# A change to a kernel

A Trainium2 kernel in raw Bass. Each change is traced through the code before it is run; then its result is given, and at the end why.

## The inputs

From the reference program:

~~~python
D_MODEL = 1024
BATCH = 1
SEQ = 256
DEPTH = 2
DEC_BATCH = 1
DEC_SEQ = 512
PAST_LEN = 128
N_MIXERS = 2
D_FF = 2816
FFN_RESIDUAL_WEIGHT = 0.5
CONV_WIDTH = 31
CONV_HALF = CONV_WIDTH // 2
N_HEADS = 8
QK_NOPE_DIM = 128
QK_ROPE_DIM = 64
V_HEAD_DIM = 128
Q_LORA_RANK = 384
KV_LORA_RANK = 256
ROPE_THETA = 10000.0
Q_BLOCK = 128
NORM_EPS = 1e-6
kernel_name = 'hybrid_conformer_mla_encoder'
_drawn_inputs = setup_inputs
def setup_inputs(seed: int = 0) -> dict:
    key = jax.random.key(seed)
    ks = iter(jax.random.split(key, 64))
    def w(shape, fan_in):
        return jax.random.normal(next(ks), shape, jnp.float32) * fan_in ** -0.5
    def g(n):
        return 1.0 + 0.01 * jax.random.normal(next(ks), (n,), jnp.float32)
    def b(n):
        return 0.01 * jax.random.normal(next(ks), (n,), jnp.float32)
    p = {}
    p['x_prompt'] = jax.random.normal(next(ks), (BATCH, SEQ, D_MODEL), jnp.float32)
    p['x_sample'] = jax.random.normal(next(ks), (DEC_BATCH, DEC_SEQ, D_MODEL), jnp.float32)
    def add_ffn(prefix):
        p[prefix + '_pre_g'] = g(D_MODEL)
        p[prefix + '_w_gate'] = w((D_MODEL, D_FF), D_MODEL)
        p[prefix + '_w_up'] = w((D_MODEL, D_FF), D_MODEL)
        p[prefix + '_w_down'] = w((D_FF, D_MODEL), D_FF)
        p[prefix + '_post_g'] = g(D_MODEL)
    add_ffn('l0_ffn1')
    p['l0_mix_pre_g'] = g(D_MODEL)
    p['l0_conv_w_pw1'] = w((D_MODEL, 2 * D_MODEL), D_MODEL)
    p['l0_conv_b_pw1'] = b(2 * D_MODEL)
    p['l0_conv_w_dw'] = w((CONV_WIDTH, D_MODEL), CONV_WIDTH)
    p['l0_conv_b_dw'] = b(D_MODEL)
    p['l0_conv_ln_g'] = g(D_MODEL)
    p['l0_conv_ln_b'] = b(D_MODEL)
    p['l0_conv_w_pw2'] = w((D_MODEL, D_MODEL), D_MODEL)
    p['l0_conv_b_pw2'] = b(D_MODEL)
    p['l0_mix_post_g'] = g(D_MODEL)
    add_ffn('l0_ffn2')
    add_ffn('l1_ffn1')
    p['l1_mix_pre_g'] = g(D_MODEL)
    p['l1_mla_w_dq'] = w((D_MODEL, Q_LORA_RANK), D_MODEL)
    p['l1_mla_q_norm_g'] = g(Q_LORA_RANK)
    p['l1_mla_w_uq'] = w((Q_LORA_RANK, N_HEADS * (QK_NOPE_DIM + QK_ROPE_DIM)), Q_LORA_RANK)
    p['l1_mla_w_dkv'] = w((D_MODEL, KV_LORA_RANK + QK_ROPE_DIM), D_MODEL)
    p['l1_mla_kv_norm_g'] = g(KV_LORA_RANK)
    p['l1_mla_w_uk'] = w((KV_LORA_RANK, N_HEADS * QK_NOPE_DIM), KV_LORA_RANK)
    p['l1_mla_w_uv'] = w((KV_LORA_RANK, N_HEADS * V_HEAD_DIM), KV_LORA_RANK)
    p['l1_mla_w_o'] = w((N_HEADS * V_HEAD_DIM, D_MODEL), N_HEADS * V_HEAD_DIM)
    p['l1_mix_post_g'] = g(D_MODEL)
    add_ffn('l1_ffn2')
    return p
def setup_inputs(seed=0):
    import zlib
    import numpy as np
    out = dict(_drawn_inputs(seed))
    spreads = {}
    factors = {'l0_ffn1_pre_g': 7.749,
     'l0_ffn1_post_g': 8.0,
     'l0_mix_pre_g': 7.321,
     'l0_conv_b_pw1': 4.33,
     'l0_conv_ln_g': 5.233,
     'l0_conv_ln_b': 4.063,
     'l0_mix_post_g': 7.168,
     'l0_ffn2_pre_g': 8.0,
     'l0_ffn2_post_g': 8.0,
     'l1_ffn1_pre_g': 8.0,
     'l1_ffn1_post_g': 8.0,
     'l1_mix_pre_g': 8.0,
     'l1_mla_q_norm_g': 8.0,
     'l1_mla_kv_norm_g': 8.0,
     'l1_mix_post_g': 64.0,
     'l1_ffn2_pre_g': 64.0,
     'l1_ffn2_post_g': 64.0,
     'l0_conv_b_dw': 4.219,
     'l0_conv_b_pw2': 3.575}
    for name, (base, spread) in spreads.items():
        noise = np.random.default_rng([zlib.crc32(name.encode()), seed]).standard_normal(out[name].shape)
        drawn = base * np.exp(spread * noise) if base else spread * noise
        out[name] = __import__('jax').numpy.asarray(drawn.astype(out[name].dtype))
    for name, factor in factors.items():
        out[name] = (out[name] * factor).astype(out[name].dtype)
    return out
~~~

## The kernel

This version passes the check below. Parts that the changes do not touch are left out, as marked.

~~~python
from contextlib import ExitStack
import concourse.bass as bass
from concourse import mybir
F32 = mybir.dt.float32
F32R = mybir.dt.float32r
I32 = mybir.dt.int32
ALU = mybir.AluOpType
ACT = mybir.ActivationFunctionType
AX_X = mybir.AxisListType.X
P = 128
D_MODEL = 1024
KT = D_MODEL // P
D_FF = 2816
PROMPT, SAMPLE = 256, 512
TOK = PROMPT + SAMPLE
TILES = TOK // P
HALF = TOK // 2
WIDE = 512
EPS = 1e-6
SUBS = ("ffn", "conv", "ffn", "ffn", "mla", "ffn")
CHUNKS = D_FF // P
FFN_BLOCKS = ((0, 3), (3, 3), (6, 4), (10, 4), (14, 4), (18, 4))
ROW_BLOCKS = ((0, 4), (4, 4))
TAPS = 31
PE_TAPS = 9
DVE_TAPS = TAPS - PE_TAPS
PAD = TAPS // 2
SEG = PROMPT + 2 * PAD
PADDED = SEG + SAMPLE + 2 * PAD
CONV_OUT = PADDED - 2 * PAD
CIN_SLOTS = 4
HEADS = 8
NOPE, ROPE, VDIM = 128, 64, 128
Q_RANK, KV_RANK = 384, 256
QT, KVT = Q_RANK // P, KV_RANK // P
LAT = QT + KVT + 1
KV_COLS = KV_RANK + ROPE
PAIRS = HEADS // 2
SCALE = float(NOPE + ROPE) ** -0.5
KEYS = SAMPLE // P
QK = 6 * HEADS
SEED = float(0x5F3759DF - (1 << 31))
ROOT_GAIN = 1024.0 / 27.0
def square_scale(count, factor=1.0):
    return ROOT_GAIN / factor / float(count) ** 0.5
def root_eps(factor=1.0):
    return EPS * (ROOT_GAIN / factor) ** 2
def factor(b):
    return 0.5 if SUBS[b] == "ffn" else 1.0
RING = 8
FIRST_SLOT = {0: 2, 1: 4, 2: 4, 3: 6, 5: 0}
MLA_SLOTS = (0, 1, 2, 3, 4, 5, 6, 7, 0, 1, 2, 3, 0, 1, 2, 3, 0, 1, 2, 4, 5, 6, 7)
DQ, LATENT_W = 0, 4
QN_UNIT, KV_UNIT = (3, 9, 11, 13), (8, 10, 12, 14)
UNIT0, SLOT = [], []
# ... lines 56 to 61 left out
UNITS = len(SLOT)
LOADS = [SLOT[:u + 1].count(SLOT[u]) for u in range(UNITS)]
def blocks(b):
    return FFN_BLOCKS if SUBS[b] == "ffn" else ROW_BLOCKS
def column_unit(b, c):
    if SUBS[b] == "conv":
        return UNIT0[b] + 2 * c
    c0 = max(s for s, _ in FFN_BLOCKS if s <= c)
    return UNIT0[b] + 3 * c0 + 2 * (c - c0)
def row_unit(b, c):
    if SUBS[b] == "conv":
        return UNIT0[b] + 2 * KT + c
    if SUBS[b] == "mla":
        return UNIT0[b] + 15 + c
    c0, n = max(s for s in FFN_BLOCKS if s[0] <= c)
    return UNIT0[b] + 3 * c0 + 2 * n + (c - c0)
VEC = {}
# ... lines 79 to 82 left out
VECS = _col
PRE_ROW, POST_ROW, PW2_ROW, Q_ROW, KV_ROW, ROWS = 0, 6, 12, 13, 14, 15
LAST_BANKS = (4, 5, 0, 1, 4, 5, 0, 1, 2, 3, 4, 5)
def out_bank(last, j):
    return LAST_BANKS[j] if last else 4 + j % 2
Q_KEYS = [(0, PROMPT) if t < 2 else (PROMPT, SAMPLE) for t in range(TILES)]
class Plan:
    def __init__(self):
        self.steps = []
        self.q = {}
        self.d = {}
        self.lat, self.lat_turn = {}, {}
        self.up_start, self.up_end, self.out_start, self.out_end = [], [], [], []
        self.freed = {}
        self.clock = 0.0
        self.free_at = {}
        self.split = 0
    def add(self, us, *step):
        self.steps.append(step)
        self.clock += us
    def free(self, unit, *event):
        self.freed[unit] = event
        self.free_at[unit] = self.clock
# ... lines 106 to 119 left out
def before(u):
    return max(i for i in range(u) if SLOT[i] == SLOT[u])
def plan():
    s = Plan()
    def up(b, c, half, middle=None):
        q = s.q[b, c, half]
        s.weights(until=column_unit(b, c) + 1)
        for part in range(2):
            s.add(4.15, "up", b, c, half, part, q)
            if part == 0 and middle is not None:
                s.add(0, *middle)
            if part == 1 and half == 1:
                for g in range(2):
                    s.free(column_unit(b, c) + g, "up", q + 1)
            s.weights()
    def number_ups(b, order):
        for c, half in order:
            s.q[b, c, half] = len(s.q)
    def down(b, n, t, h):
        c0, nc = blocks(b)[n]
        d = len(s.d)
        s.d[b, n, t, h] = d
        s.weights(until=row_unit(b, c0 + nc - 1))
        s.add(0.68 * nc, "down", b, n, t, h, d)
        if t == TILES - 1 and h == 1:
            for c in range(c0, c0 + nc):
                s.free(row_unit(b, c), "out", d + 1)
        s.weights()
# ... lines 148 to 160 left out
    def turn(b, t):
        s.add(0.9, "turn", b, t)
    def opening(b, order):
        for i, (c, half) in enumerate(order):
            up(b, c, half, ("pre", b, 5) if b > 0 and i == 0 else None)
            s.add(0, "take" if SUBS[b] == "ffn" else "glu", b, c, half, s.q[b, c, half])
            if i == 0:
                turn(b, 3)
            if i == 1:
                turn(b, 4)
                turn(b, 5)
    for b, kind in enumerate(SUBS):
# ... lines 173 to 240 left out
            def lat_turn(which, t):
                s.lat_turn[which, t] = len(s.lat_turn)
                s.add(0.35, "lat_turn", which, t)
            def latent(which):
                t = next(q_parts if which == "q" else kv_parts)
                s.lat[which, t] = len(s.lat)
                s.add(4.15 if which == "q" else 3.5, "latent", which, t, s.lat[which, t])
                if (which, t) == ("q", 5):
                    for i in range(3):
                        s.free(UNIT0[b] + i, "latent", s.lat["q", 5] + 1)
                s.weights()
# ... lines 252 to 315 left out
def trunk(nc, x_in, weights, vectors, rows, rope_in, ident_in, y_out):
    work = plan()
    with ExitStack() as ctx:
        place, spot = [(nc.sbuf_base + 31) // 32 * 32], {}
        def sbuf(name, shape, dt=F32):
            size = 4
            for n in shape[1:]:
                size *= n
            spot[name] = place[0]
            place[0] += (size + 31) // 32 * 32
            return nc.alloc_sbuf_tensor_at(name, shape, dt, offset=spot[name])
        def over(name, shape, offset, dt=F32):
            return nc.alloc_sbuf_tensor_at(name, shape, dt, offset=offset)
        def sem(name):
            return ctx.enter_context(nc.semaphore(name))
        x = sbuf("x", [P, TILES, D_MODEL])
        xn = sbuf("xn", [P, 2, KT, TOK], F32R)
        y = sbuf("y", [P, TILES, D_MODEL])
        hid = sbuf("hid", [P, 2, 4, TOK], F32R)
        w_hi = sbuf("w_hi", [P, RING, D_MODEL], F32R)
        w_stage = sbuf("w_stage", [P, RING, D_MODEL])
        w_lo = over("w_lo", [P, RING, D_MODEL], spot["w_stage"], F32R)
        g_pre = sbuf("g_pre", [P, D_MODEL])
        g_post = sbuf("g_post", [P, D_MODEL])
        act_out = sbuf("act_out", [P, 2, WIDE])
        junk = sbuf("junk", [P, D_MODEL])
        ident = sbuf("ident", [P, P])
        vec = sbuf("vec", [P, VECS])
        rope = sbuf("rope", [P, TILES, 2, ROPE])
        stat = sbuf("stat", [P, 2, TILES, 8])
        bn = sbuf("bn", [P, TILES, 12])
        soft = sbuf("soft", [P, 4, 3])
        spare = (place[0] + 31) // 32 * 32
        room = nc.sbuf_usable_end - spare
        cin = over("cin", [P, CIN_SLOTS, D_MODEL], spot["y"])
        co = over("co", [P, KT, TOK], spot["hid"])
        cacc = over("cacc", [P, 2, CONV_OUT], spare)
        tap_w = over("tap_w", [P, 2, PE_TAPS, P], spare + (2 * CONV_OUT * 4 + 31) // 32 * 32)
        xh = over("xh", [P, 2, D_MODEL], spare)
        zs = over("zs", [P, 2, KT, P], spare + 2 * D_MODEL * 4)
        lat_tok = over("lat_tok", [P, TILES, Q_RANK + KV_RANK], spare)
        lat = over("lat", [P, 2, LAT, TOK], spot["y"], F32R)
        lat_g = over("lat_g", [P, Q_RANK + KV_RANK], spot["hid"] + 4 * TOK * 4)
        qn = over("qn", [P, 2, 2, TOK], spot["hid"] + 4 * TOK * 4, F32R)
        kn = over("kn", [P, 2, 2, TOK], spot["w_hi"] + 4 * D_MODEL * 4, F32R)
        val = over("val", [P, 2, 2, TILES, VDIM], spot["w_stage"] + 4 * D_MODEL * 4, F32R)
        qr3 = [over("qr3_hi", [P, TOK], spot["g_pre"], F32R), over("qr3_lo", [P, TOK], spot["junk"], F32R)]
        probs = over("probs", [P, 3, SAMPLE], spare)
        pt = [[over("pt0_hi", [P, KEYS, 2 * P], spot["w_hi"] + 7 * D_MODEL * 4, F32R),
               over("pt0_lo", [P, KEYS, 2 * P], spot["w_stage"] + 7 * D_MODEL * 4, F32R)],
              [over("pt1_hi", [P, KEYS, 2 * P], spare + 3 * SAMPLE * 4, F32R),
               over("pt1_lo", [P, KEYS, 2 * P], spare + 3 * SAMPLE * 4 + KEYS * 2 * P * 4, F32R)]]
        assert room >= max(2 * CONV_OUT * 4 + 2 * PE_TAPS * P * 4 + 32, 4 * D_MODEL * 4,
                           TILES * (Q_RANK + KV_RANK) * 4, 3 * SAMPLE * 4 + 2 * KEYS * 2 * P * 4), room
        ps = ctx.enter_context(nc.psum_tensor("ps", [P, 8, WIDE], F32))
        x_loaded = [sem(f"x_loaded{t}") for t in range(TILES)]
        vec_loaded, ident_loaded, rope_loaded = sem("vec_loaded"), sem("ident_loaded"), sem("rope_loaded")
        pre_loaded, post_loaded, lat_g_loaded = sem("pre_loaded"), sem("post_loaded"), sem("lat_g_loaded")
        w_loaded = [sem(f"w_loaded{s}") for s in range(RING)]
        w_rounded, w_split = sem("w_rounded"), sem("w_split")
        up_full, act_done, prod_done, h_hi, up_done = (
            sem(n) for n in ("up_full", "act_done", "prod_done", "h_hi", "up_done"))
        out_full, y_done, y_sq, t_ready, x_done, x_sq = (
            sem(n) for n in ("out_full", "y_done", "y_sq", "t_ready", "x_done", "x_sq"))
        xn_ready, turn_full, turn_hi, turn_done = (
            sem(n) for n in ("xn_ready", "turn_full", "turn_hi", "turn_done"))
        newton = sem("newton")
        pads, tap_w_ready, taps_full, tap_done, chains_done, conv_done = (
            sem(n) for n in ("pads", "tap_w_ready", "taps_full", "tap_done", "chains_done", "conv_done"))
        ln_full, ln_stat, ln_xh, ln_back, ln_act, ln_hi, ln_done = (
            sem(n) for n in ("ln_full", "ln_stat", "ln_xh", "ln_back", "ln_act", "ln_hi", "ln_done"))
        lat_full, lat_sq, rope_part, lat_done = (
            sem(n) for n in ("lat_full", "lat_sq", "rope_part", "lat_done"))
        lat_turn_full, lat_hi, lat_turned = sem("lat_turn_full"), sem("lat_hi"), sem("lat_turned")
        rq_full, rq_done, rq_turn_full, qr_hi, qr_done = (
            sem(n) for n in ("rq_full", "rq_done", "rq_turn_full", "qr_hi", "qr_done"))
        proj_full, proj_hi, proj_done = sem("proj_full"), sem("proj_hi"), sem("proj_done")
        s_full, s_max, s_nmax, s_exp, s_inv, p_done = (
            sem(n) for n in ("s_full", "s_max", "s_nmax", "s_exp", "s_inv", "p_done"))
        pt_full, pt_hi, pt_done = sem("pt_full"), sem("pt_hi"), sem("pt_done")
        pv_full, o_hi, o_done, stored = sem("pv_full"), sem("o_hi"), sem("o_done"), sem("stored")
        def cols(half):
            return slice(half * HALF, (half + 1) * HALF)
        def toks(t):
            return slice(t * P, (t + 1) * P)
        def half_row(h):
            return slice(h * WIDE, (h + 1) * WIDE)
        def v(name, k):
            return vec[:, VEC[name] + k:VEC[name] + k + 1]
        def norm_no(b, t):
            return b * TILES + t
        key_tok = [act_out.rearrange("p a n -> p (a n)")[:, t * P:(t + 1) * P] for t in range(TILES)]
        key_tmp = [act_out.rearrange("p a n -> p (a n)")[:, (TILES + i) * P:(TILES + i + 1) * P] for i in range(2)]
        def ffn_no(b, q):
            return q - 2 * KT * (b > 1)
        def qr(p, i, rows_, cols_):
            return xn[rows_, i, 2 * p + 3, cols_] if p < 3 else qr3[i][rows_, cols_]
        LN_BANKS = (0, 2, 6)
        block = ctx.enter_context(nc.Block())
        @block.sync
        def _(sp):
            def row(to, n, loaded):
                sp.dma_start(to, rows[n:n + 1, :].broadcast_to([P, D_MODEL])).then_inc(loaded, 16)
            def load(u):
                sp.dma_start(w_stage[:, SLOT[u], :], weights[u]).then_inc(w_loaded[SLOT[u]], 16)
            def load_x(t):
                sp.dma_start(x[:, t, :], x_in[toks(t), :]).then_inc(x_loaded[t], 16)
            load_x(0)
            row(g_pre[:, :], PRE_ROW, pre_loaded)
            sp.dma_start(ident[:, :], ident_in).then_inc(ident_loaded, 16)
            load_x(1)
            load_x(2)
            load(0)
            load(1)
            load_x(3)
            load(2)
            load(3)
            load_x(4)
# ... lines 434 to 441 left out
            for u in range(RING, UNITS):
                for b, kind in enumerate(SUBS):
                    middle = UNIT0[b] + (KV_UNIT[1] if kind == "mla" else 9)
                    if u == middle and b > 0:
                        sp.wait_ge(t_ready, TILES * b)
                        row(g_post[:, :], POST_ROW + b, post_loaded)
                    if u == middle and kind != "mla" and b + 1 < len(SUBS):
                        sp.wait_ge(xn_ready, TILES * (b + 1))
                        row(g_pre[:, :], PW2_ROW if kind == "conv" else PRE_ROW + b + 1, pre_loaded)
                if u == UNIT0[2]:
                    sp.wait_ge(y_done, work.out_start[1] + 2 * TILES)
                    row(g_pre[:, :], PRE_ROW + 2, pre_loaded)
                if u == UNIT0[4] + LATENT_W:
                    sp.wait_ge(out_full, work.out_end[3])
                    sp.dma_start(lat_g[:, 0:Q_RANK], rows[Q_ROW:Q_ROW + 1, 0:Q_RANK].broadcast_to([P, Q_RANK])
                                 ).then_inc(lat_g_loaded, 16)
                    sp.dma_start(lat_g[:, Q_RANK:], rows[KV_ROW:KV_ROW + 1, 0:KV_RANK].broadcast_to([P, KV_RANK])
                                 ).then_inc(lat_g_loaded, 16)
                what, n = work.freed[before(u)]
                if what == "up":
                    sp.wait_ge(up_full, n)
                elif what == "out":
                    sp.wait_ge(out_full, n)
                elif what == "latent":
                    sp.wait_ge(lat_full, n)
                elif what == "proj":
                    sp.wait_ge(proj_full, n)
                else:
                    sp.wait_ge(pv_full, n)
                if u == row_unit(4, 4):
                    row(g_pre[:, :], PRE_ROW + 5, pre_loaded)
                load(u)
            for t in range(TILES):
                sp.wait_ge(x_done, norm_no(5, t) + 1)
                sp.dma_start(y_out[toks(t), :], x[:, t, :]).then_inc(stored, 16)
            sp.wait_ge(stored, 16 * TILES)
        @block.gpsimd
        def _(pool):
            for kind, *at in work.steps:
                if kind == "split":
                    u, = at
                    s = SLOT[u]
                    pool.wait_ge(w_rounded, u + 1)
                    pool.tensor_tensor(w_lo[:, s, :], w_stage[:, s, :], w_hi[:, s, :].bitcast(F32),
                                       ALU.subtract).then_inc(w_split, 1)
                elif kind == "post":
                    b, t = at
                    pool.wait_ge(t_ready, norm_no(b, t) + 1)
                    pool.tensor_tensor(x[:, t, :], x[:, t, :], y[:, t, :], ALU.add).then_inc(x_done, 1)
                elif kind == "back":
                    t, = at
                    pool.wait_ge(ln_hi, t + 1)
                    pool.tensor_tensor(xn[:, 1, :, toks(t)], zs[:, t % 2, :, :], xn[:, 0, :, toks(t)].bitcast(F32),
                                       ALU.subtract).then_inc(ln_done, 1)
        @block.tensor
        def _(pe):
            def mm3(out, a, m, start, stop):
                pe.matmul(out, a[0], m[0], start=start, stop=False)
                pe.matmul(out, a[0], m[1], start=False, stop=False)
                return pe.matmul(out, a[1], m[0], start=False, stop=stop)
            def both(t, k, c):
                return [t[:, i, k, c] for i in range(2)]
            def unit(u, c0, n):
                return [t[:, SLOT[u], c0:c0 + n] for t in (w_hi, w_lo)]
            def flat(s0, s1, c0, n):
                return [t[:, s0:s1, :].rearrange("p a n -> p (a n)")[:, c0:c0 + n] for t in (w_hi, w_lo)]
            def up(b, c, half, part, q):
                bank, u, r = 2 * (q % 2), column_unit(b, c), q - work.up_start[b]
                if part == 0:
                    pe.wait_ge(w_split, u + 2)
                    pe.wait_ge(turn_done, 2 * norm_no(b, 3 * half + 3))
                    if r < 2:
# ... lines 514 to 517 left out
                for k in range(4 * part, 4 * part + 4):
                    for g in range(2):
                        mm = mm3(ps[:, bank + g, 0:HALF], unit(u + g, k * P, P), both(xn, k, cols(half)),
                                 k == 0, k == KT - 1)
                if part == 1:
                    mm.then_inc(up_full, 1)
            def down(b, n, t, h, d):
# ... lines 525 to 527 left out
                if j == 0:
                    pe.wait_ge(w_split, row_unit(b, c0 + nc_ - 1) + 1)
                if SUBS[b] == "ffn":
                    if j in (0, TILES):
# ... lines 532 to 550 left out
            def turn(b, t):
                no = norm_no(b, t)
                pe.wait_ge(xn_ready, no + 1)
                for i in range(2):
                    if no > 0:
                        pe.wait_ge(turn_done, 2 * (no - 1) + i + 1)
                    for k in range(4):
                        mm = pe.transpose(ps[:, 6 + i, k * P:(k + 1) * P],
                                          y[:, t, (4 * i + k) * P:(4 * i + k + 1) * P], ident[:, :])
                    mm.then_inc(turn_full, 1)
# ... lines 561 to 576 left out
            def stats(t):
                base = LN_BANKS[t % 3]
                pe.wait_ge(conv_done, KT)
                if t >= 3:
                    pe.wait_ge(ln_act, t - 2)
                for k in range(KT):
                    mm = pe.transpose(ps[:, base + k // 4, k % 4 * P:(k % 4 + 1) * P], co[:, k, toks(t)], ident[:, :])
                mm.then_inc(ln_full, 1)
            def back(t):
                base = LN_BANKS[t % 3]
                pe.wait_ge(ln_xh, t + 1)
                for k in range(KT):
                    mm = pe.transpose(ps[:, base + k // 4, k % 4 * P:(k % 4 + 1) * P],
                                      xh[:, t % 2, k * P:(k + 1) * P], ident[:, :])
                mm.then_inc(ln_back, 1)
            def latent(which, t, i):
                pe.wait_ge(turn_done, 2 * norm_no(4, t + 1))
                pe.wait_ge(w_split, UNIT0[4] + (3 if which == "q" else 7))
                if i < 4:
                    pe.wait_ge(y_done, work.out_end[3] - 5 + i)
                else:
                    pe.wait_ge(lat_done, i - 3)
                n = Q_RANK if which == "q" else KV_COLS
                for k in range(KT):
                    w = flat(0, 3, k * n, n) if which == "q" else flat(4, 8, k * n, n)
                    mm = mm3(ps[:, i % 4, 0:n], both(xn, k, toks(t)), w, k == 0, k == KT - 1)
                mm.then_inc(lat_full, 1)
            def lat_turn(which, t):
                pe.wait_ge(lat_done, work.lat[which, t] + 1)
                if t == 0:
                    pe.wait_ge(y_done, work.out_end[3])
                else:
                    pe.wait_ge(lat_turned, work.lat_turn[which, t - 1] + 1)
                bank, c0 = (4, 0) if which == "q" else (5, Q_RANK)
                for k in range(3):
                    src = key_tok[t] if c0 + k * P == Q_RANK + KV_RANK else lat_tok[:, t, c0 + k * P:c0 + (k + 1) * P]
                    mm = pe.transpose(ps[:, bank, k * P:(k + 1) * P], src, ident[:, :])
                mm.then_inc(lat_turn_full, 1)
            def rope_q(t):
                pe.wait_ge(lat_turned, work.lat_turn["q", t] + 1)
                pe.wait_ge(w_split, UNIT0[4] + 8)
                if t < 2:
                    pe.wait_ge(lat_done, 11 + t)
                else:
                    pe.wait_ge(rq_done, t - 1)
                for k in range(QT):
                    mm = mm3(ps[:, 2 + t % 2, :], both(lat, k, toks(t)), flat(4, 8, KT * KV_COLS + k * WIDE, WIDE),
                             k == 0, k == QT - 1)
                mm.then_inc(rq_full, 1)
            def rope_turn(t):
                pe.wait_ge(rq_done, t + 1)
                if t >= 2:
                    pe.wait_ge(qr_done, t - 1)
                for p in range(PAIRS):
                    mm = pe.transpose(ps[:, 6 + t % 2, p * P:(p + 1) * P], act_out[:, t % 2, p * P:(p + 1) * P],
                                      ident[:, :])
                mm.then_inc(rq_turn_full, 1)
            def proj(h, i):
                no, bank, p, e = 6 * h + i, i % 2, h // 2, h % 2 * P
                if no < 2:
                    pe.wait_ge(lat_done, 9 + no)
                    pe.wait_ge(lat_turned, work.lat_turn["q", 3 * no + 2] + 1)
                else:
                    pe.wait_ge(proj_done, no - 1)
                    pe.wait_ge(lat_turned, 2 * TILES)
                if i < 2:
                    u = UNIT0[4] + QN_UNIT[p]
                    pe.wait_ge(w_split, u + 1)
                    for k in range(QT):
                        mm = mm3(ps[:, bank, 0:HALF], unit(u, k * 2 * P + e, P), both(lat, k, cols(i)),
                                 k == 0, k == QT - 1)
                elif i < 4:
                    u = UNIT0[4] + KV_UNIT[p]
                    pe.wait_ge(w_split, u + 1)
                    for k in range(KVT):
                        mm = mm3(ps[:, bank, 0:HALF], unit(u, k * 4 * P + e, P), both(lat, QT + k, cols(i - 2)),
                                 k == 0, k == KVT - 1)
                else:
                    u = UNIT0[4] + KV_UNIT[p]
                    for t in range(4) if i == 4 else range(4, 6):
                        for k in range(KVT):
                            mm = mm3(ps[:, bank, t % 4 * P:(t % 4 + 1) * P], both(lat, QT + k, toks(t)),
                                     unit(u, k * 4 * P + 2 * P + e, P), k == 0, k == KVT - 1)
                mm.then_inc(proj_full, 1)
            def score(n):
                h, t = n // 6, n % 6
                k0, nk = Q_KEYS[t]
                if t == 0:
                    pe.wait_ge(proj_done, 6 * h + 4)
                if n < 2:
                    pe.wait_ge(rq_done, 5 + n)
                    pe.wait_ge(qr_done, TILES)
                else:
                    pe.wait_ge(s_exp, n - 1)
                out, ks = ps[:, 2 + n % 2, 0:nk], slice(k0, k0 + nk)
                mm3(out, [qn[:, h % 2, i, toks(t)] for i in range(2)],
                    [kn[:, h % 2, i, ks] for i in range(2)], True, False)
                r = slice(h % 2 * ROPE, (h % 2 + 1) * ROPE)
                mm3(out, [qr(h // 2, i, r, toks(t)) for i in range(2)], [lat[r, i, LAT - 1, ks] for i in range(2)],
                    False, True).then_inc(s_full, 1)
            def probs_turn(n):
                nk = Q_KEYS[n % 6][1]
                pe.wait_ge(p_done, n + 1)
                if n >= 2:
                    pe.wait_ge(pt_done, n - 1)
                for k in range(nk // P):
                    mm = pe.transpose(ps[:, 4 + n % 2, k * P:(k + 1) * P], probs[:, n % 3, k * P:(k + 1) * P],
                                      ident[:, :])
                mm.then_inc(pt_full, 1)
            def value(j):
                h = j // 3
                k0, nk = Q_KEYS[2 * (j % 3)]
                pe.wait_ge(pt_done, 2 * j + 2)
                if j % 3 == 0:
                    pe.wait_ge(proj_done, 6 * h + 6)
                if j >= 2:
                    pe.wait_ge(o_done, j - 1)
                for k in range(nk // P):
                    mm = mm3(ps[:, 6 + j % 2, 0:2 * P], [val[:, h % 2, i, k0 // P + k, :] for i in range(2)],
                             [pt[j % 2][i][:, k, :] for i in range(2)], k == 0, k == nk // P - 1)
                mm.then_inc(pv_full, 1)
            pe.wait_ge(ident_loaded, 16)
            for kind, *at in work.steps:
# ... lines 700 to 713 left out
                elif kind == "lat_turn":
                    lat_turn(*at)
                elif kind == "rope_q":
                    rope_q(*at)
                elif kind == "rope_turn":
                    rope_turn(*at)
# ... lines 720 to 728 left out
        def _(act):
            def split(u):
                s = SLOT[u]
                act.wait_ge(w_loaded[s], 16 * LOADS[u])
                act.activation(w_hi[:, s, :], w_stage[:, s, :], ACT.Copy).then_inc(w_rounded, 1)
            def up(b, c, half, part, q):
                if part == 0:
# ... lines 736 to 745 left out
            def take(b, c, half, q):
                c0 = max(s for s, _ in FFN_BLOCKS if s <= c)
                act.wait_ge(prod_done, ffn_no(b, q) + 1)
                act.activation(hid[:, 0, c - c0, cols(half)], ps[:, 2 * (q % 2) + 1, 0:HALF], ACT.Copy
                               ).then_inc(h_hi, 1)
            squares = [(x_loaded[0], 0)]
            def squared(ins, done, n):
                ins.then_inc(done, 1)
                squares[0] = (done, n)
            def down(b, n, t, h, d):
                if n == len(blocks(b)) - 1:
                    act.wait_ge(y_done, d + 1)
                    act.wait_ge(*squares[0])
                    squared(act.activation(junk[:, half_row(h)], y[:, t, half_row(h)], ACT.Square,
                                           scale=square_scale(D_MODEL, factor(b)), accum_out=stat[:, 0, t, h:h + 1]),
                            y_sq, 2 * norm_no(b, t) + h + 1)
            def square_x(b, t):
                if squares[0][1] > 0:
                    act.wait_ge(*squares[0])
                squared(act.activation(junk[:, :], x[:, t, :], ACT.Square, scale=square_scale(D_MODEL),
                                       accum_out=stat[:, 1, t, 0:1]), x_sq, norm_no(b, t) + 1)
            def enter(t):
                act.wait_ge(x_loaded[t], 16)
                square_x(0, t)
            def pre(b, t):
                if b > 0:
                    act.wait_ge(x_done, norm_no(b - 1, t) + 1)
                    square_x(b, t)
            def turn(b, t):
                for i in range(2):
                    act.wait_ge(turn_full, 2 * norm_no(b, t) + i + 1)
                    act.activation(xn[:, 0, 4 * i:4 * i + 4, toks(t)], ps[:, 6 + i, :].rearrange(
                        "p (a n) -> p a n", a=4), ACT.Copy).then_inc(turn_hi, 1)
            def tap_weights(c):
                if c >= 2:
                    act.wait_ge(taps_full, c - 1)
                for i in range(PE_TAPS):
                    ins = act.activation(tap_w[:, c % 2, i, :], ident[:, :], ACT.Copy,
                                         scale=v("w_dw", c * TAPS + DVE_TAPS + i))
                ins.then_inc(tap_w_ready, 1)
            def back(t):
                base = LN_BANKS[t % 3]
                act.wait_ge(ln_back, t + 1)
                if t >= 2:
                    act.wait_ge(ln_done, t - 1)
                for k in range(KT):
                    ins = act.activation(zs[:, t % 2, k, :], ps[:, base + k // 4, k % 4 * P:(k % 4 + 1) * P],
                                         ACT.Silu, bias=v("ln_b", k), scale=v("ln_g", k))
                ins.then_inc(ln_act, 1)
                act.wait_ge(ln_act, t + 1)
                act.activation(xn[:, 0, :, toks(t)], zs[:, t % 2, :, :], ACT.Copy).then_inc(ln_hi, 1)
            def latent(which, t, i):
                n = Q_RANK if which == "q" else KV_RANK
                act.wait_ge(lat_full, i + 1)
                act.wait_ge(*squares[0])
                squared(act.activation(junk[:, 0:n], ps[:, i % 4, 0:n], ACT.Square, scale=square_scale(n),
                                       accum_out=stat[:, int(which == "kv"), t, 0:1]), lat_sq, i + 1)
            def lat_turn(which, t):
                k0, bank = (0, 4) if which == "q" else (QT, 5)
                act.wait_ge(lat_turn_full, work.lat_turn[which, t] + 1)
                act.activation(lat[:, 0, k0:k0 + 3, toks(t)], ps[:, bank, 0:3 * P].rearrange(
                    "p (a n) -> p a n", a=3), ACT.Copy).then_inc(lat_hi, 1)
            def rope_turn(t):
                act.wait_ge(rq_turn_full, t + 1)
                for p in range(PAIRS):
                    ins = act.activation(qr(p, 0, slice(0, P), toks(t)), ps[:, 6 + t % 2, p * P:(p + 1) * P], ACT.Copy)
                ins.then_inc(qr_hi, 1)
            def proj(h, i):
                no, bank = 6 * h + i, i % 2
                act.wait_ge(proj_full, no + 1)
                if i < 2:
                    to, src = qn[:, h % 2, 0, cols(i)], ps[:, bank, 0:HALF]
                elif i < 4:
                    to, src = kn[:, h % 2, 0, cols(i - 2)], ps[:, bank, 0:HALF]
                else:
                    t0, nt = (0, 4) if i == 4 else (4, 2)
                    to = val[:, h % 2, 0, t0:t0 + nt, :]
                    src = ps[:, bank, 0:nt * P].rearrange("p (a n) -> p a n", a=nt)
                act.activation(to, src, ACT.Copy).then_inc(proj_hi, 1)
            def score(n):
                nk = Q_KEYS[n % 6][1]
                act.wait_ge(s_nmax, n + 1)
                if n >= 3:
                    act.wait_ge(pt_full, n - 2)
                act.activation(probs[:, n % 3, 0:nk], ps[:, 2 + n % 2, 0:nk], ACT.Exp, bias=soft[:, 1, n % 3:n % 3 + 1],
                               scale=SCALE, accum_out=soft[:, 2, n % 3:n % 3 + 1]).then_inc(s_exp, 1)
            def probs_turn(n):
                nt, j = Q_KEYS[n % 6][1] // P, n // 2
                act.wait_ge(pt_full, n + 1)
                if j >= 2:
                    act.wait_ge(pv_full, j - 1)
                act.activation(pt[j % 2][0][:, 0:nt, n % 2 * P:(n % 2 + 1) * P], ps[:, 4 + n % 2, 0:nt * P].rearrange(
                    "p (a n) -> p a n", a=nt), ACT.Copy).then_inc(pt_hi, 1)
            def value(j):
                act.wait_ge(pv_full, j + 1)
                q0 = j % 3 * 2 * P
                act.activation(xn[:, 0, j // 3, q0:q0 + 2 * P], ps[:, 6 + j % 2, 0:2 * P], ACT.Copy).then_inc(o_hi, 1)
            vec_waited = False
            for kind, *at in work.steps:
                if kind == "tap_w" and not vec_waited:
                    act.wait_ge(vec_loaded, 16)
                    vec_waited = True
                if kind == "split":
                    split(*at)
                elif kind == "up":
                    up(*at)
# ... lines 852 to 880 left out
        def _(dve):
            steps = [0]
            def stepped(ins):
                steps[0] += 1
                ins.then_inc(newton, 1)
            def inverse_root(c):
                dve.wait_ge(newton, steps[0])
# ... lines 888 to 899 left out
            def columns(which, t):
                return [stat[:, which, t, i:i + 1] for i in range(8)]
            def take(b, c, half, q):
                c0 = max(s for s, _ in FFN_BLOCKS if s <= c)
                up_ps = ps[:, 2 * (q % 2) + 1, 0:HALF]
                dve.wait_ge(act_done, q + 1)
                dve.tensor_tensor(up_ps, act_out[:, q % 2, 0:HALF], up_ps, ALU.mult).then_inc(prod_done, 1)
                dve.wait_ge(h_hi, ffn_no(b, q) + 1)
                dve.tensor_tensor(hid[:, 1, c - c0, cols(half)], up_ps, hid[:, 0, c - c0, cols(half)].bitcast(F32),
                                  ALU.subtract).then_inc(up_done, 1)
            def down(b, n, t, h, d):
                last = n == len(blocks(b)) - 1
                src, dst = ps[:, out_bank(last, 2 * t + h), :], y[:, t, half_row(h)]
                dve.wait_ge(out_full, d + 1)
                if n > 0:
                    dve.tensor_tensor(dst, dst, src, ALU.add).then_inc(y_done, 1)
                elif SUBS[b] == "conv":
                    dve.wait_ge(pre_loaded, 48)
                    dve.tensor_tensor(dst, src, g_pre[:, half_row(h)], ALU.add).then_inc(y_done, 1)
                else:
                    dve.tensor_copy(dst, src).then_inc(y_done, 1)
            def post(b, t):
                c = columns(0, t)
                dve.wait_ge(y_sq, 2 * norm_no(b, t) + 2)
                stepped(dve.tensor_scalar(c[2], c[0], c[1], root_eps(factor(b)), ALU.add, ALU.add))
                inverse_root(c)
                if t == 0:
                    dve.wait_ge(post_loaded, 16 * (b + 1))
                dve.scalar_tensor_tensor(y[:, t, :], y[:, t, :], c[7], g_post[:, :], ALU.mult, ALU.mult
                                         ).then_inc(t_ready, 1)
            def pre(b, t):
                c = columns(1, t)
                dve.wait_ge(x_sq, norm_no(b, t) + 1)
                stepped(dve.tensor_scalar(c[2], c[0], root_eps(), None, ALU.add))
                inverse_root(c)
                if t == 0:
                    dve.wait_ge(pre_loaded, 16 * (b + 1 + (b > 1)))
                dve.scalar_tensor_tensor(y[:, t, :], x[:, t, :], c[7], g_pre[:, :], ALU.mult, ALU.mult
                                         ).then_inc(xn_ready, 1)
            def turn(b, t):
                for i in range(2):
                    dve.wait_ge(turn_hi, 2 * norm_no(b, t) + i + 1)
                    dst = [xn[:, j, 4 * i:4 * i + 4, toks(t)] for j in range(2)]
                    dve.tensor_tensor(dst[1], ps[:, 6 + i, :].rearrange("p (a n) -> p a n", a=4), dst[0].bitcast(F32),
                                      ALU.subtract).then_inc(turn_done, 1)
            def glu(b, c, half, q):
                slot = c % CIN_SLOTS
                dve.wait_ge(act_done, q + 1)
                if half == 0 and c < CIN_SLOTS:
                    for f, n in ((0, PAD), (PAD + PROMPT, 2 * PAD), (SEG + PAD + SAMPLE, PAD)):
                        dve.memset(cin[:, slot, f:f + n], 0.0).then_inc(pads, 1)
                spans = (((0, PROMPT, PAD), (PROMPT, HALF, SEG + PAD)) if half == 0
                         else ((0, HALF, SEG + PAD + HALF - PROMPT),))
                for f, t, to in spans:
                    ins = dve.scalar_tensor_tensor(cin[:, slot, to:to + t - f], ps[:, 2 * (q % 2), f:t], v("b_pw1", c),
                                                   act_out[:, q % 2, f:t], ALU.add, ALU.mult)
                ins.then_inc(up_done, 1)
            def chain(c, first, end):
                if first == 0:
# ... lines 959 to 962 left out
                for j in range(first, end):
# ... lines 964 to 970 left out
                    else:
                        ins = dve.tensor_scalar(out, src, w, v("b_dw", c), ALU.mult, ALU.add)
                    ins.then_inc(tap_done, 1)
            def convolved(c):
                base = 4 + 2 * (c % 2)
                dve.wait_ge(tap_done, (c + 1) * DVE_TAPS)
                dve.tensor_tensor(cacc[:, 0, :], cacc[:, 0, :], cacc[:, 1, :], ALU.add).then_inc(chains_done, 1)
                dve.wait_ge(chains_done, c + 1)
                dve.wait_ge(taps_full, c + 1)
                dve.tensor_tensor(co[:, c, 0:PROMPT], cacc[:, 0, 0:PROMPT], ps[:, base, 0:PROMPT], ALU.add)
                dve.tensor_tensor(co[:, c, PROMPT:TOK], cacc[:, 0, SEG:CONV_OUT], ps[:, base + 1, 0:SAMPLE],
                                  ALU.add).then_inc(conv_done, 1)
            def stats(t):
# ... lines 984 to 994 left out
                for i in range(2):
                    ins = dve.tensor_scalar(xh[:, t % 2, half_row(i)], ps[:, base + i, :], c[0], c[7],
                                            ALU.subtract, ALU.mult)
                ins.then_inc(ln_xh, 1)
            parts = [0]
            def roped(ins):
                parts[0] += 1
                ins.then_inc(rope_part, 1)
            def latent(which, t, i):
                q = which == "q"
# ... lines 1005 to 1007 left out
                if not q:
                    k, key = src[:, KV_RANK:KV_COLS], key_tok[t]
                    at = ROPE // 2
                    tmp = key_tmp[t % 2]
                    roped(dve.tensor_tensor(tmp[:, 0:ROPE], k, rope[:, t, 0, :], ALU.mult))
                    roped(dve.tensor_tensor(tmp[:, ROPE:ROPE + at], k[:, at:ROPE], rope[:, t, 1, 0:at], ALU.mult))
                    roped(dve.tensor_tensor(tmp[:, ROPE + at:], k[:, 0:at], rope[:, t, 1, at:], ALU.mult))
                stepped(dve.tensor_scalar(c[2], c[0], root_eps(), None, ALU.add))
                inverse_root(c)
                if i == 0:
                    dve.wait_ge(lat_g_loaded, 32)
                ins = dve.scalar_tensor_tensor(lat_tok[:, t, c0:c0 + n], src[:, 0:n], c[7], lat_g[:, c0:c0 + n],
                                               ALU.mult, ALU.mult)
                if not q:
                    dve.wait_ge(rope_part, parts[0])
                    a, b_ = (tmp[:, j * ROPE:(j + 1) * ROPE].rearrange("p (o n) -> p o n", o=1).broadcast_to([P, 2, ROPE])
                             for j in range(2))
                    ins = dve.tensor_tensor(key.rearrange("p (o n) -> p o n", o=2), a, b_, ALU.add)
                ins.then_inc(lat_done, 1)
            def lat_turn(which, t):
                k0, bank = (0, 4) if which == "q" else (QT, 5)
                dve.wait_ge(lat_hi, work.lat_turn[which, t] + 1)
                dve.tensor_tensor(lat[:, 1, k0:k0 + 3, toks(t)], ps[:, bank, 0:3 * P].rearrange("p (a n) -> p a n", a=3),
                                  lat[:, 0, k0:k0 + 3, toks(t)].bitcast(F32), ALU.subtract).then_inc(lat_turned, 1)
            def rope_q(t):
                at = ROPE // 2
                src = ps[:, 2 + t % 2, :].rearrange("p (h n) -> p h n", h=HEADS)
                tmp = act_out[:, t % 2, :].rearrange("p (h n) -> p h n", h=HEADS)
                def table(which, f, n):
                    return rope[:, t, which:which + 1, f:f + n].broadcast_to([P, HEADS, n])
                dve.wait_ge(rq_full, t + 1)
                if t >= 2:
                    dve.wait_ge(rq_turn_full, t - 1)
                roped(dve.tensor_tensor(tmp[:, :, 0:at], src[:, :, at:], table(1, 0, at), ALU.mult))
                roped(dve.tensor_tensor(tmp[:, :, at:], src[:, :, 0:at], table(1, at, at), ALU.mult))
                dve.wait_ge(rope_part, parts[0])
                roped(dve.tensor_tensor(src, src, table(0, 0, ROPE), ALU.mult))
                dve.wait_ge(rope_part, parts[0])
                dve.tensor_tensor(tmp, src, tmp, ALU.add).then_inc(rq_done, 1)
            def rope_turn(t):
                dve.wait_ge(qr_hi, t + 1)
                for p in range(PAIRS):
                    ins = dve.tensor_tensor(qr(p, 1, slice(0, P), toks(t)), ps[:, 6 + t % 2, p * P:(p + 1) * P],
                                            qr(p, 0, slice(0, P), toks(t)).bitcast(F32), ALU.subtract)
                ins.then_inc(qr_done, 1)
            def proj(h, i):
                no, bank = 6 * h + i, i % 2
                dve.wait_ge(proj_hi, no + 1)
                if i < 2:
                    to, src = [qn[:, h % 2, j, cols(i)] for j in range(2)], ps[:, bank, 0:HALF]
                elif i < 4:
                    to, src = [kn[:, h % 2, j, cols(i - 2)] for j in range(2)], ps[:, bank, 0:HALF]
                else:
                    t0, nt = (0, 4) if i == 4 else (4, 2)
                    to = [val[:, h % 2, j, t0:t0 + nt, :] for j in range(2)]
                    src = ps[:, bank, 0:nt * P].rearrange("p (a n) -> p a n", a=nt)
                dve.tensor_tensor(to[1], src, to[0].bitcast(F32), ALU.subtract).then_inc(proj_done, 1)
            def score(n):
                nk, s = Q_KEYS[n % 6][1], n % 3
                dve.wait_ge(s_full, n + 1)
                dve.tensor_reduce(soft[:, 0, s:s + 1], ps[:, 2 + n % 2, 0:nk], AX_X, ALU.max).then_inc(s_max, 1)
                dve.wait_ge(s_max, n + 1)
                dve.tensor_scalar(soft[:, 1, s:s + 1], soft[:, 0, s:s + 1], -SCALE, None, ALU.mult).then_inc(s_nmax, 1)
            def divide(n):
                nk, s = Q_KEYS[n % 6][1], n % 3
                dve.wait_ge(s_exp, n + 1)
                dve.reciprocal(soft[:, 3, s:s + 1], soft[:, 2, s:s + 1]).then_inc(s_inv, 1)
                dve.wait_ge(s_inv, n + 1)
                dve.tensor_scalar(probs[:, s, 0:nk], probs[:, s, 0:nk], soft[:, 3, s:s + 1], None,
                                  ALU.mult).then_inc(p_done, 1)
            def probs_turn(n):
                nt, j = Q_KEYS[n % 6][1] // P, n // 2
                dve.wait_ge(pt_hi, n + 1)
                to = [pt[j % 2][i][:, 0:nt, n % 2 * P:(n % 2 + 1) * P] for i in range(2)]
                dve.tensor_tensor(to[1], ps[:, 4 + n % 2, 0:nt * P].rearrange("p (a n) -> p a n", a=nt),
                                  to[0].bitcast(F32), ALU.subtract).then_inc(pt_done, 1)
            def value(j):
                q0 = j % 3 * 2 * P
                dve.wait_ge(o_hi, j + 1)
                dve.tensor_tensor(xn[:, 1, j // 3, q0:q0 + 2 * P], ps[:, 6 + j % 2, 0:2 * P],
                                  xn[:, 0, j // 3, q0:q0 + 2 * P].bitcast(F32), ALU.subtract).then_inc(o_done, 1)
            waited = [False, False]
            for kind, *at in work.steps:
                if kind == "glu" and not waited[0]:
                    dve.wait_ge(vec_loaded, 16)
                    waited[0] = True
                if kind == "latent" and not waited[1]:
                    dve.wait_ge(rope_loaded, 16)
                    waited[1] = True
# ... lines 1097 to 1132 left out
WEIGHT_SETS = (("ffn", "l0_ffn1_"), ("conv", "l0_conv_"), ("ffn", "l0_ffn2_"),
               ("ffn", "l1_ffn1_"), ("mla", "l1_mla_"), ("ffn", "l1_ffn2_"))
PRE = ("l0_ffn1_pre_g", "l0_mix_pre_g", "l0_ffn2_pre_g", "l1_ffn1_pre_g", "l1_mix_pre_g", "l1_ffn2_pre_g")
POST = tuple(n.replace("_pre_", "_post_") for n in PRE)
def kernel(**inputs):
# ... lines 1138 to 1143 left out
    def put(t):
        nonlocal u
        t = t.reshape(P, -1)
        units[u, :, :t.shape[1]] = t
        u += 1
    def tiles(w):
        return w.reshape(-1, P, w.shape[1]).transpose(1, 0, 2)
    def columns(w, c):
        put(tiles(w[:, c * P:(c + 1) * P]))
    for kind, pre in WEIGHT_SETS:
# ... lines 1154 to 1170 left out
            def nope(p):
                put(tiles(uq[:, 2 * p:2 * p + 2, :NOPE].reshape(Q_RANK, -1)))
            def keys_values(p):
                put(tiles(np.concatenate([t[:, 2 * p:2 * p + 2].reshape(KV_RANK, -1) for t in (uk, uv)], 1)))
# ... lines 1175 to 1190 left out
    def column(name, t):
        t = t.reshape(-1, P).T
        vectors[:, VEC[name]:VEC[name] + t.shape[1]] = t
# ... lines 1194 to 1212 left out
    args = [nc.dram_tensor(n, t.shape, F32, kind="ExternalInput").ap() for n, t in arrays.items()]
    out = nc.dram_tensor("y_out", (TOK, D_MODEL), F32, kind="ExternalOutput").ap()
# ... lines 1215 to 1218 left out
~~~

## The check

Each version is built for the chip and then run in the instruction-level simulator with its race detector on. The run must end, and the outputs must be finite and agree with the reference within bounds. A version can fail by a data race, a semaphore race, a deadlock, NaN or inf, wrong values, a read of memory that it has not written, or a refusal by the build. The simulator fills memory that was never written with NaN and refuses most reads of bytes that still belong to an earlier tile.

## Change 1, to the kernel above

~~~diff
--- before.py
+++ after.py
@@ -359,7 +359,7 @@
         qn = over("qn", [P, 2, 2, TOK], spot["hid"] + 4 * TOK * 4, F32R)
         kn = over("kn", [P, 2, 2, TOK], spot["w_hi"] + 4 * D_MODEL * 4, F32R)
         val = over("val", [P, 2, 2, TILES, VDIM], spot["w_stage"] + 4 * D_MODEL * 4, F32R)
-        qr3 = [over("qr3_hi", [P, TOK], spot["g_pre"], F32R), over("qr3_lo", [P, TOK], spot["junk"], F32R)]
+        qr7 = [over("qr7_hi", [P, TOK], spot["g_pre"], F32R), over("qr7_lo", [P, TOK], spot["junk"], F32R)]
         probs = over("probs", [P, 3, SAMPLE], spare)
         pt = [[over("pt0_hi", [P, KEYS, 2 * P], spot["w_hi"] + 7 * D_MODEL * 4, F32R),
                over("pt0_lo", [P, KEYS, 2 * P], spot["w_stage"] + 7 * D_MODEL * 4, F32R)],
@@ -387,6 +387,7 @@
         lat_full, lat_sq, rope_part, lat_done = (
             sem(n) for n in ("lat_full", "lat_sq", "rope_part", "lat_done"))
         lat_turn_full, lat_hi, lat_turned = sem("lat_turn_full"), sem("lat_hi"), sem("lat_turned")
+        blanks = sem("blanks")
         rq_full, rq_done, rq_turn_full, qr_hi, qr_done = (
             sem(n) for n in ("rq_full", "rq_done", "rq_turn_full", "qr_hi", "qr_done"))
         proj_full, proj_hi, proj_done = sem("proj_full"), sem("proj_hi"), sem("proj_done")
@@ -408,8 +409,19 @@
         key_tmp = [act_out.rearrange("p a n -> p (a n)")[:, (TILES + i) * P:(TILES + i + 1) * P] for i in range(2)]
         def ffn_no(b, q):
             return q - 2 * KT * (b > 1)
-        def qr(p, i, rows_, cols_):
-            return xn[rows_, i, 2 * p + 3, cols_] if p < 3 else qr3[i][rows_, cols_]
+        def qr(h, i, rows_, cols_):
+            return xn[rows_, i, h + 1, cols_] if h + 1 < HEADS else qr7[i][rows_, cols_]
+        def own_rows(h):
+            return slice(h % 2 * ROPE, (h % 2 + 1) * ROPE)
+        def rope_places(t):
+            def places(i):
+                even = [(xn[0:ROPE, i, 1:8:2, toks(t)], (0, 4))]
+                odd = [(xn[ROPE:P, i, 2:7:2, toks(t)], (0, 3)), (qr7[i][ROPE:P, toks(t)].rearrange(
+                    "p (a n) -> p a n", a=1), (3, 1))]
+                return even, odd
+            return tuple(zip(places(0), places(1)))
+        def turned_pairs(t, e, p0, n):
+            return ps[e * ROPE:(e + 1) * ROPE, 6 + t % 2, p0 * P:(p0 + n) * P].rearrange("p (a n) -> p a n", a=n)
         LN_BANKS = (0, 2, 6)
         block = ctx.enter_context(nc.Block())
         @block.sync
@@ -477,10 +489,28 @@
             sp.wait_ge(stored, 16 * TILES)
         @block.gpsimd
         def _(pool):
+            done = [0, 0]
             for kind, *at in work.steps:
                 if kind == "split":
+                    done[0] += 1
+                elif kind == "rope_q" and at[0] < 4:
+                    done[1] += 4
+                if kind == "rope_q" and at[0] < 4:
+                    pool.wait_ge(lat_full, 2 * TILES)
+                    if at[0] == 3:
+                        pool.wait_ge(lat_done, 2 * TILES)
+                    for h in (2 * at[0], 2 * at[0] + 1):
+                        other = own_rows(h + 1)
+                        for i in range(2):
+                            if h + i > 0:
+                                pool.wait_ge(blanks, 2 * h + i)
+                            pool.wait_ge(w_split, done[0])
+                            pool.memset(qr(h, i, other, slice(0, TOK)).bitcast(F32), 0.0).then_inc(blanks, 1)
+                elif kind == "split":
                     u, = at
                     s = SLOT[u]
+                    if u > UNIT0[4]:
+                        pool.wait_ge(blanks, done[1])
                     pool.wait_ge(w_rounded, u + 1)
                     pool.tensor_tensor(w_lo[:, s, :], w_stage[:, s, :], w_hi[:, s, :].bitcast(F32),
                                        ALU.subtract).then_inc(w_split, 1)
@@ -663,6 +693,7 @@
                 k0, nk = Q_KEYS[t]
                 if t == 0:
                     pe.wait_ge(proj_done, 6 * h + 4)
+                    pe.wait_ge(blanks, 2 * h + 2)
                 if n < 2:
                     pe.wait_ge(rq_done, 5 + n)
                     pe.wait_ge(qr_done, TILES)
@@ -671,8 +702,7 @@
                 out, ks = ps[:, 2 + n % 2, 0:nk], slice(k0, k0 + nk)
                 mm3(out, [qn[:, h % 2, i, toks(t)] for i in range(2)],
                     [kn[:, h % 2, i, ks] for i in range(2)], True, False)
-                r = slice(h % 2 * ROPE, (h % 2 + 1) * ROPE)
-                mm3(out, [qr(h // 2, i, r, toks(t)) for i in range(2)], [lat[r, i, LAT - 1, ks] for i in range(2)],
+                mm3(out, [qr(h, i, slice(0, P), toks(t)) for i in range(2)], [lat[:, i, LAT - 1, ks] for i in range(2)],
                     False, True).then_inc(s_full, 1)
             def probs_turn(n):
                 nk = Q_KEYS[n % 6][1]
@@ -807,8 +837,9 @@
                     "p (a n) -> p a n", a=3), ACT.Copy).then_inc(lat_hi, 1)
             def rope_turn(t):
                 act.wait_ge(rq_turn_full, t + 1)
-                for p in range(PAIRS):
-                    ins = act.activation(qr(p, 0, slice(0, P), toks(t)), ps[:, 6 + t % 2, p * P:(p + 1) * P], ACT.Copy)
+                for e, (hi, _) in enumerate(rope_places(t)):
+                    for to, (p0, n) in hi:
+                        ins = act.activation(to, turned_pairs(t, e, p0, n), ACT.Copy)
                 ins.then_inc(qr_hi, 1)
             def proj(h, i):
                 no, bank = 6 * h + i, i % 2
@@ -1046,9 +1077,9 @@
                 dve.tensor_tensor(tmp, src, tmp, ALU.add).then_inc(rq_done, 1)
             def rope_turn(t):
                 dve.wait_ge(qr_hi, t + 1)
-                for p in range(PAIRS):
-                    ins = dve.tensor_tensor(qr(p, 1, slice(0, P), toks(t)), ps[:, 6 + t % 2, p * P:(p + 1) * P],
-                                            qr(p, 0, slice(0, P), toks(t)).bitcast(F32), ALU.subtract)
+                for e, places in enumerate(rope_places(t)):
+                    for (hi, (p0, n)), (lo, _) in zip(*places):
+                        ins = dve.tensor_tensor(lo, turned_pairs(t, e, p0, n), hi.bitcast(F32), ALU.subtract)
                 ins.then_inc(qr_done, 1)
             def proj(h, i):
                 no, bank = 6 * h + i, i % 2
~~~

### Trace

1. Hunks in order.
 - `qr3` is renamed `qr7`: same [P, TOK] F32R views over `g_pre` and `junk`.
 - New semaphore `blanks`.
 - `qr(h, i, ...)` is now per head: `xn` slots 1..7 for heads 0..6, `qr7` for head 7. Helpers `own_rows`, `rope_places` and `turned_pairs` are added.
 - The Pool loop gains sixteen memsets on the first four `rope_q` steps, plus waits on `lat_full`, `lat_done`, `blanks` and `w_split`. Splits gain a wait on `blanks`.
 - PE `score` waits `blanks`, and its rope product uses 128 rows instead of 64.
 - ACT and DVE `rope_turn` use strided destinations, with three instructions each instead of four.

2. Does the new contraction give the same number? Head h holds its query in `own_rows(h)`, and the other 64 rows are to be zero. The moving operand is `lat[:, i, LAT - 1, ks]`. In `lat_turn("kv", t)`, c0 = 384 and k = 2 gives 640 = `Q_RANK + KV_RANK`, so the source is `key_tok[t]`. That was written as `key.rearrange("p (o n) -> p o n", o=2)` from a broadcast pair, so the key stands in columns 0..63 and again in 64..127. After the transpose both row halves hold the finite key. Zero times finite adds nothing, and the own half gives the old product.

3. Are heads placed where `score` reads them? PSUM columns p\*128.. hold pair p, with head 2p in rows 0..63 and head 2p+1 in rows 64..127.
 - Even: `xn[0:ROPE, i, 1:8:2, ...]` is slots 1, 3, 5, 7, that is heads 0, 2, 4, 6 from pairs 0..3.
 - Odd: `xn[ROPE:P, i, 2:7:2, ...]` is slots 2, 4, 6, that is heads 1, 3, 5 from pairs 0..2. `qr7` rows 64..127 take pair 3, head 7.
 - `qr(h)` reads slot h+1, or `qr7` at h = 7. All eight agree.

4. Does the tuple unpacking work? `tuple(zip(places(0), places(1)))` is ((even_hi, even_lo), (odd_hi, odd_lo)). ACT takes `(hi, _)` and iterates the list of (destination, (p0, n)). DVE zips hi with lo and unpacks `(hi, (p0, n)), (lo, _)`. Shapes are [64, 4, 128], [64, 3, 128] and [64, 1, 128] on both sides. Source and destination begin at partition 0 or at 64 together. The DVE subtract has one PSUM and one SBUF input, which the Trainium skill allows, and the partition comes from dim 0 alone.

5. Do the zeros cover every byte read? h = 0 clears slot 1 rows 64..127; h = 1 clears slot 2 rows 0..63; a middle head, h = 4, clears slot 5 rows 64..127; h = 7 has `own_rows(8)` = rows 0..63 of `qr7`. Each is done for i = 0 and 1 over `slice(0, TOK)`. The own rows are written by six `rope_turn` calls, t = 0..5, covering 768 tokens, and `score` waits `qr_done` 6 at n < 2. Nothing is left over from the previous contents.

6. Can a memset strike data still wanted in `xn`? The latents read all eight slots, for tokens t. Pool waits `lat_full` at `2 * TILES` = 12, one increment for each of the 12 latents, attached to the last matmul. Those matmuls themselves waited on `turn_done`, so the ACT and DVE writes of `xn` are also behind it. `rope_turn` now also writes slots 1, 2, 4 and 6. Its PE side is behind `rq_done`, and `rope_q(0)` and `rope_q(1)` wait `lat_done` 11 and 12; matmuls complete in order. Slots 3, 5 and 7 had the same need. The exact step order of latents lies in left-out lines, but bank numbers (latent 10 in bank 2, `rope_q(0)` in bank 2) put latents ahead.

7. And `qr7` on `g_pre` and `junk`? Heads 6 and 7 are cleared at t = 3, after `lat_done` 12. `g_pre` was last read by DVE `pre(4, t)`, whose `xn_ready` leads to the turns and to the latents. `junk` is written by the ACT squares of the latents; DVE uses their sums (c[0]) before it increments `lat_done`. The wait itself is in the left-out part of `latent`, though the statistic needs it. The next `g_pre` load, at `row_unit(4, 4)`, follows the release of slot 4, whose event is left out; its need, head 7's last score, is unchanged.

8. Can a result overwrite a query too early? `value` writes `xn[:, i, h]` for head h, and slot h holds the query of head h-1. For j = 3, head 1, slot 1 is written after `pv_full` 4; PE ran head 0's scores, and their `blanks` wait, before. For head 7, slot 7 holds head 6, also finished. Slot 0 holds no query. The later `down` of the mixer reads slots 0..7, all fully rewritten by then.

9. Does concurrent work overlap? A memset in slot 1 rows 64..127 may run beside ACT writing slot 1 rows 0..63: partitions are disjoint. The odd and `qr7` cases mirror it.

10. Do the counts on `blanks` hold? At t = 0 the memsets are (0,0), (0,1), (1,0), (1,1); waits 1, 2, 3 precede the last three. At t = 2, h = 4, i = 0 waits 8. At t = 3, h = 7, i = 1 waits 15 and its increment makes 16. PE waits 2h+2: 2 for head 0, 10 for head 4, 16 for head 7. Only Pool increments, each ordered behind the previous by a wait, so no other increment can meet a wait.

11. Is `w_split` still sound? `done[0]` counts splits already issued by Pool, so the wait is on earlier instructions of the same queue. Later splits wait `blanks` at `done[1]`, memsets already issued. Before the first `rope_q`, units above `UNIT0[4]` wait for 0, which holds at once.

12. Could Pool's new stall close a cycle? Pool at `rope_q(0)` waits for twelve latents. These need `w_split` up to `UNIT0[4] + 7`, while `rope_q` itself needs +8; those splits stand ahead in the step list if `weights` keeps its order (left out). The latents also need `y_done`, `lat_done` and turns, and the turns need Pool's `post(3, t)`, earlier on its queue. At t = 3 the wait on `lat_done` needs only DVE latents, whose inputs need no later Pool work. PE first needs `blanks` in `score`, which already needs all six rope turns, so the four memset groups come earlier in the list. No cycle appears.

13. Operand legality of the memset: a Pool write to SBUF at partition 0 or 64, 64 rows, contiguous 768 elements, viewed as F32 through `bitcast`. PE then reads the same bytes as F32R. Every other F32R operand was written through an F32R view, so might the builder want the rounding type on the producer? The Trainium skill does not say, and 0.0 is exact in either form. This remains the one open point, and no printed line decides it.

14. PSUM banks 6 and 7 in `rope_turn`: PE waits `qr_done` t-1 before refilling, ACT increments `qr_hi` on its third instruction, and DVE follows. ScalarE and VectorE are strict FIFO, so the last increment stands for all three, as the earlier four did.

15. Weighing: no race, miscount or wrong placement was found. The riskiest new access is the Pool memset into `xn` slots that the latents were reading; `pool.wait_ge(lat_full, 2 * TILES)` closes it, and `pe.wait_ge(blanks, 2 * h + 2)` closes its reader. The residue is a possible builder objection to F32 zeros read as F32R, ranked well below a pass. The forecast is that the version passes.

Verdict before the run: it passes the check (chance of passing: 83 in 100).

### Result

The version passed the check. It also gave the right result on a Trainium2 chip.

## Why change 1 passed

A near version failed with a data race:

~~~text
RaceCondition: Serialization hazard (Pool instruction with Q7 core 4 writing SBUF partitions 64-79 then Pool instruction with Q7 core 0 writing SBUF partitions 64-79): the earlier instruction is Pool instruction #268 and engine Pool is only synchronized with Pool instructions through #264 when the current instruction issues; two Q7 cores both reading, or both writing, the same 16 SBUF partitions at the same time can corrupt data and hang the Pool engine (seen on trn2 hardware). Make the Pool engine wait for the earlier instruction's completion before it issues the current one.
Earlier instruction:
[cut]
~~~

From that version to this one:

~~~diff
--- before.py
+++ after.py
@@ -490,5 +490,10 @@
         @block.gpsimd
         def _(pool):
+            done = [0, 0]
             for kind, *at in work.steps:
+                if kind == "split":
+                    done[0] += 1
+                elif kind == "rope_q" and at[0] < 4:
+                    done[1] += 4
                 if kind == "rope_q" and at[0] < 4:
                     pool.wait_ge(lat_full, 2 * TILES)
@@ -498,8 +503,13 @@
                         other = own_rows(h + 1)
                         for i in range(2):
+                            if h + i > 0:
+                                pool.wait_ge(blanks, 2 * h + i)
+                            pool.wait_ge(w_split, done[0])
                             pool.memset(qr(h, i, other, slice(0, TOK)).bitcast(F32), 0.0).then_inc(blanks, 1)
                 elif kind == "split":
                     u, = at
                     s = SLOT[u]
+                    if u > UNIT0[4]:
+                        pool.wait_ge(blanks, done[1])
                     pool.wait_ge(w_rounded, u + 1)
                     pool.tensor_tensor(w_lo[:, s, :], w_stage[:, s, :], w_hi[:, s, :].bitcast(F32),
~~~

The easiest break is on the Pool queue, among its own writes. The rule comes from the message: two Q7 cores must not both write the same 16 SBUF partitions at once. The Trainium skill (GPSIMD engine) supplies the base: consecutive Pool instructions are no barrier between cores.

Cores are counted from the operand's start partition. A split's `tensor_tensor` covers 128 partitions from 0, so core 4 writes 64-79. The memset for h = 0 clears `own_rows(1)`, rows 64 to 127, so core 0 writes 64-79. These are different bytes but the same partitions. The message's "core 4 ... then ... core 0" is therefore likely a split followed by a start-64 memset; it names #268 but no opcode.

`pool.wait_ge(w_split, done[0])` now holds each memset until every split issued so far has completed. The reverse order, memset then split, is held by `pool.wait_ge(blanks, done[1])`. No message shows that half (not run). The counts fit: `done[0]` counts splits in step order, and `done[1]` is 4, 8, 12, 16. The `post` adds for sub-layer 3 lie behind `lat_full`, through `x_done`, `xn_ready` and the turns.

The trace in hindsight. The passing forecast rested on steps 2 to 6 (values, placement, coverage, latent readers) and 10 to 12 (counts, no cycle); recounted, sixteen memsets, waits 1 to 15 and PE waits 2, 10, 16 are right.

The gap is the hazard the near version shows. Step 11 checks `w_split` and `blanks` only as satisfiable waits, step 9 compares memsets with ACT alone, and step 15 names `lat_full` as the closing line. None asks which core writes partitions 64-79 in a split and in a memset.

The result settles step 13's doubt for this memset: its F32 zeros read as F32R are accepted. Steps 6, 7, 8 and 12 leaned partly on left-out ordering.

To carry over. When a change adds Pool writes at a start partition other than 0 beside 128-partition Pool work, work out each instruction's core for each 16 partitions, and find a completion wait in both orders wherever the cores differ.
